# A change to a kernel

A Trainium2 kernel in Tile. Each change is traced through the code before it is run; then its result is given, and at the end why.

## The inputs

From the reference program:

~~~python
D_MODEL = 1024
BATCH = 1
SEQ = 256
DEPTH = 2
CTX_LEN = 256
GRID_W = 64
N_MIXERS = 2
D_FF = 4 * D_MODEL
S5_GROUP_CH = 16
S5_GROUPS = D_MODEL // S5_GROUP_CH
S5_STATE = 64
S5_DT_MIN = 1e-3
S5_DT_MAX = 1e-1
GDN_KEY_HEADS = 8
GDN_VALUE_HEADS = 16
GDN_HEAD_DIM = 128
GDN_QK_DIM = GDN_KEY_HEADS * GDN_HEAD_DIM
GDN_V_DIM = GDN_VALUE_HEADS * GDN_HEAD_DIM
GDN_CHUNK = 64
GDN_CONV = 5
GDN_IN_DIM = 2 * GDN_QK_DIM + 2 * GDN_V_DIM + 4 * GDN_VALUE_HEADS
N_S5_LAYERS = (DEPTH + 1) // 2
N_GDN_LAYERS = DEPTH // 2
NORM_EPS = 1e-6
kernel_name = 'hybrid_s5_gated_deltanet_dit'
~~~

The reference program's inputs, by name, type and shape:

~~~text
x: float32 [1, 256, 1024]
c: float32 [1, 1024]
ctx: float32 [1, 256, 1024]
c_ctx: float32 [1024]
ada_w: float32 [2, 1024, 6144]
ada_b: float32 [2, 6144]
norm1_w: float32 [2, 1024]
norm2_w: float32 [2, 1024]
mlp_w1: float32 [2, 1024, 4096]
mlp_w2: float32 [2, 4096, 1024]
s5_lam_re: float32 [1, 2, 64, 64]
s5_lam_im: float32 [1, 2, 64, 64]
s5_log_dt: float32 [1, 2, 64]
s5_b_re: float32 [1, 2, 64, 64, 16]
s5_b_im: float32 [1, 2, 64, 64, 16]
s5_c_re: float32 [1, 2, 64, 16, 64]
s5_c_im: float32 [1, 2, 64, 16, 64]
s5_d: float32 [1, 1024]
s5_w_glu: float32 [1, 1024, 2048]
gdn_w_in: float32 [1, 1024, 6208]
gdn_conv_w: float32 [1, 5, 4096]
gdn_a_log: float32 [1, 2, 16]
gdn_dt_bias: float32 [1, 2, 16]
gdn_onorm_w: float32 [1, 128]
gdn_w_out: float32 [1, 2048, 1024]
final_norm_w: float32 [1024]
~~~

## The kernel

This version passes the check below. Parts that the changes do not touch are left out, as marked.

~~~python
from contextlib import ExitStack
import numpy as np
import concourse.bass as bass
import concourse.tile as tile
from concourse import mybir
from concourse._compat import with_exitstack
F32 = mybir.dt.float32
F32R = mybir.dt.float32r
F16 = mybir.dt.float16
BF16 = mybir.dt.bfloat16
AF = mybir.ActivationFunctionType
OP = mybir.AluOpType
class Clock:
# ... lines 14 to 19 left out
        self.step = 0.0
# ... lines 21 to 30 left out
    def region(self, ap):
        lo = ap.offset
# ... lines 33 to 40 left out
    def access(self, ap):
        T = ap.tensor
# ... lines 43 to 45 left out
        if T.name not in self.slot:
            s = self.slots.setdefault(tag, [0.0] * max(1, T.tag_meta.bufs))
            n = min(range(len(s)), key=s.__getitem__)
            if self.fill:
                n = self.turn[tag] = (self.turn.get(tag, n - 1) + 1) % len(s)
            self.slot[T.name] = (s, n, max(s[n], self.first.get(tag, 0.0)) if self.fill else s[n])
            self.fresh.append(tag)
        return self.slot[T.name][2]
    def ready(self, ap):
        t = self.access(ap)
        lo, hi = self.region(ap)
        for a, b, e, *_ in self.wr.get(ap.tensor.name, ()):
# ... lines 58 to 60 left out
    def later(self, ap, eng):
        t = 0.0
        lo, hi = self.region(ap) if eng != "tensor" else (0, 1 << 30)
        for L in (self.wr, self.rd):
            for x in L.get(ap.tensor.name, ()):
# ... lines 66 to 68 left out
    def probe(self, eng, ready, cost=0.03):
# ... lines 70 to 74 left out
        return max(self.t.get(eng, 0.0), ready), None
    def place(self, eng, ready, cost):
# ... lines 77 to 81 left out
        else:
            t = self.t.get(eng, 0.0)
# ... lines 84 to 103 left out
    def follow(self, start, ins):
        L, late = self.log, start - self.window
        if self.prio <= self.urgent:
            L.append((max(start, L[-1][0]) if L else start, ins.name))
# ... lines 108 to 110 left out
        if L and L[0][0] <= late:
            self.tc.add_manual_dep(ins, L[0][1], mybir.DependencyInfo(mybir.DependencyClass.NoSync, mybir.DependencyReason.DATA),
                                   reason="follow")
    def shift(self, d):
# ... lines 115 to 120 left out
        for s in self.slots.values():
# ... lines 122 to 126 left out
    def rate(self, t):
        return 1 if self.ticks.get(int(t / self.TICK) - 1, 0) >= 3060 else 2
    def count(self, a, b, n):
        i, j = int(a / self.TICK), int(b / self.TICK)
        f = (min(b, (i + 1) * self.TICK) - a) / (b - a)
        self.ticks[i] = self.ticks.get(i, 0) + n * f
        if j > i:
            self.ticks[j] = self.ticks.get(j, 0) + n * (1 - f)
    def issue(self, eng, op, args, kw):
        aps = [a for a in list(args) + list(kw.values()) if hasattr(a, "tensor") and hasattr(a, "ap")]
        if not aps:
            return 0, 0
        out = [aps[0]] + ([kw["accum_out"]] if kw.get("accum_out") is not None else [])
        ins = [a for a in aps if not any(a is o for o in out)]
# ... lines 141 to 143 left out
        start = max([self.ready(a) for a in ins] + [self.access(o) for o in out] + [self.later(o, eng) if self.fill else 0.0 for o in out])
        if not self.fill:
            start = max(start, self.t.get(eng, 0.0))
        if eng == "sync":
            size = n * aps[0].ap[0][1] * 4
            self.t[eng] = max(self.t.get(eng, 0.0), start) + 0.6
            end = max(self.t.get("dma", 0.0), start + 1.3) + size / 360e3
            self.t["dma"] = end
            end += 0.7
        else:
            if not self.fill:
                if eng == "tensor":
                    four = ins[0].dtype == F32
# ... lines 157 to 159 left out
                    p0, np_ = out[0].offset // self.row(out[0]) % 128, aps[0].ap[0][1]
# ... lines 161 to 178 left out
            else:
                psum = any(bass.MemoryType.PSUM in str(x.space) for x in ins)
                extra = sum(hasattr(kw.get(k), "ap") for k in ("scale", "bias"))
                if eng == "tensor":
                    four = ins[0].dtype == F32
                    slow = self.rate(start)
                    p0, np_ = out[0].offset // self.row(out[0]) % 128, aps[0].ap[0][1]
                    cols = range(p0 // 32, min(4, (p0 + np_ + 31) // 32))
                    kind = str(ins[0].dtype)
# ... lines 188 to 193 left out
                    self.count(start, end, n * passes * ins[0].ap[0][1] / 128)
# ... lines 195 to 197 left out
                elif eng == "vector":
                    flat = op == "tensor_copy" or op == "tensor_scalar" and not psum
                    cost = (66 - 4 * psum + n * (6 if op == "reciprocal" else 0.5 if flat and not psum else 1)) / 960
                    if op in ("tensor_scalar",) or op == "scalar_tensor_tensor":
                        cost += 0.06 * any(hasattr(x, "ap") for x in ([args[2]] if len(args) > 2 else []) + [kw.get("scalar")])
# ... lines 203 to 214 left out
        for a in ins:
# ... lines 216 to 218 left out
        self.step = max(self.step, end)
        return start, end - lat if eng != "sync" else self.t[eng]
class Engine:
    def __init__(self, eng, name, clock):
        self.eng, self.name, self.clock = eng, name, clock
    def __getattr__(self, op):
# ... lines 225 to 227 left out
        def call(*args, **kw):
# ... lines 229 to 234 left out
            if c.window is not None and self.name == "tensor" and c.prio is not None:
                c.follow(p[0], r.ins)
# ... lines 237 to 241 left out
        self.nc, self.clock = nc, Clock()
        self.clock.tc = tc
# ... lines 244 to 257 left out
class Task:
    def __init__(self, gen, prio=0, after=(), eng="tensor"):
        self.gen, self.prio, self.after, self.eng = gen, prio, [a for a in after if a], eng
        self.end, self.ready, self.gate = None, 0.0, None
        self.held = False
def drive(clock, tasks, grain=0.25, until=None):
    live = [t for t in tasks if t.end is None]
    while live and not (until and all(t.end is not None for t in until)):
        best = None
        for t in live:
            if any(d.end is None for d in t.after) or t.held or (t.gate and t.gate.free == 0):
                continue
            start = max([t.ready] + [d.end for d in t.after])
            start = clock.probe(t.eng, start)[0] if clock.fill and t.eng != "sync" else max(start, clock.t.get(t.eng, 0.0))
            key = (int(start / grain), t.prio)
            if best is None or key < best[0]:
                best = (key, t)
        assert best, "no step can go on"
        t = best[1]
        clock.step = 0.0
        clock.prio = t.prio
        try:
            r = next(t.gen)
            t.gate = r if isinstance(r, Slots) else None
            t.held = r is HOLD
            if r is HOLD:
                continue
            for o in live:
                o.held = False
            if not t.gate:
                t.ready = clock.step if r is None else r
        except StopIteration:
            t.end = t.ready = max(t.ready, clock.step)
            live.remove(t)
            for o in live:
                o.held = False
    clock.prio = None
    clock.base = clock.tc.cur_priority = clock.base + 400000
    return live
# ... lines 297 to 370 left out
NW = 5
NC0 = 8
class K:
    def __init__(self, ctx, tc, ins, outs):
        self.tc, self.nc, self.I, self.O = tc, Timed(tc), ins, outs
        self.clock = self.nc.clock
# ... lines 377 to 379 left out
        self.dram = self.pool(ctx, "dram", 1, space=bass.MemoryType.DRAM)
# ... lines 381 to 390 left out
    def pin(self, ins):
        return self.tc.keep_in_program_order(ins)
# ... lines 393 to 401 left out
        cc = pool.tile([128, 8, 2], F32, name="cc")
        nc.sync.dma_start(cc, self.I["cc"])
        th = pool.tile([128, 8, 2], F32, name="cth")
        nc.scalar.activation(th, cc, AF.Tanh, scale=0.5)
        nc.vector.scalar_tensor_tensor(th, th, 1.0, cc, op0=OP.add, op1=OP.mult)
# ... lines 407 to 411 left out
    def ada_load(self, l, b, room=()):
        nc = self.nc
        room = list(room)
# ... lines 415 to 425 left out
    def ada(self, l, b, pool):
# ... lines 427 to 429 left out
        for kt in range(8):
# ... lines 431 to 434 left out
            while len(self.aw.get((l, b), ())) < 2 * kt + 2:
                yield HOLD
            ws = self.aw[l, b][2 * kt:2 * kt + 2]
            yield ws[1][2]
            for q in range(4):
                nc.tensor.matmul(acc[32 * q:32 * q + 32, :], self.crep[:, kt].rearrange("p a b -> p (a b)"),
                                 ws[q // 2][0][:, q % 2 * 512:q % 2 * 512 + 512], start=kt == 0, stop=False, skip_group_check=True)
            if kt == 6:
                nc.tensor.matmul(acc, self.ident, bias, start=False, stop=False, skip_group_check=True)
            for _, ring, _ in ws:
# ... lines 445 to 456 left out
        src = tp.rearrange("p (q v j s r) -> p v j q s r", q=4, v=2, j=2, s=2)
        for v in range(2):
            dst = self.mcol[l][:, 2 * b + v].rearrange("p s (j q) -> p j q s", j=2)
            nc.scalar.copy(dst, src[:, v, :, :, :, 0])
# ... lines 461 to 472 left out
    def s5_powers(self, lam):
        nc = self.nc
        W = 64
        n = [0]
        room = self.U.rearrange("p a b -> p (a b)")
        def t():
            n[0] += 1
            k = 1792 + W * (n[0] % 36)
            return room[:, k:k + W]
        lr, li, ld = lam[:, 0], lam[:, 1], lam[:, 2]
        V = nc.vector
        def tt(a, b, op, o=None):
            o = t() if o is None else o
            V.tensor_tensor(o, a, b, op=op)
            return o
        def ts(a, s1, o1, s2=None, o2=None):
            o = t()
            if s2 is None:
                V.tensor_scalar(o, a, s1, None, op0=o1)
            else:
                V.tensor_scalar(o, a, s1, s2, op0=o1, op1=o2)
            return o
        def exp_parts(x):
            th = t()
            nc.scalar.activation(th, x, AF.Tanh, scale=1.0 / 16)
            den = ts(th, -1.0, OP.mult, 1.0, OP.add)
            r = t()
            V.reciprocal(r, den)
            return th, r
        def exp_of(x):
            th, r = exp_parts(x)
            e = t()
            V.scalar_tensor_tensor(e, th, 1.0, r, op0=OP.add, op1=OP.mult)
            for _ in range(3):
                e = tt(e, e, OP.mult)
            return e
        dt = exp_of(ld)
        zr, zi = tt(lr, dt, OP.mult), tt(li, dt, OP.mult)
        th, r = exp_parts(zr)
        magic = 12582912.0
        k = ts(zi, 0.15915494309189535, OP.mult)
        k = ts(k, magic, OP.add)
        k = ts(k, magic, OP.subtract)
        ang = zi
        for c in (6.28125, 1.9353032112121582e-03, 4.574386e-09):
            a2 = t()
            V.scalar_tensor_tensor(a2, k, -c, ang, op0=OP.mult, op1=OP.add)
            ang = a2
        ang = ts(ang, 3.1415925, OP.min, -3.1415925, OP.max)
        neg = ts(ang, -1.0, OP.mult)
        aabs = tt(ang, neg, OP.max)
        carg = ts(aabs, -1.0, OP.mult, 1.5707963267948966, OP.add)
        sn, cs, sh = t(), t(), t()
        nc.scalar.activation(sn, ang, AF.Sin)
        nc.scalar.activation(cs, carg, AF.Sin)
        nc.scalar.activation(sh, ang, AF.Sin, scale=0.5)
        mag, em = t(), t()
        V.scalar_tensor_tensor(mag, th, 1.0, r, op0=OP.add, op1=OP.mult)
        V.scalar_tensor_tensor(em, th, 2.0, r, op0=OP.mult, op1=OP.mult)
        for _ in range(3):
            mag = tt(mag, mag, OP.mult)
# ... lines 534 to 540 stand in the diff
        def cmul(out, x, y, j):
            p, q = [room[:, 896 * k:896 * k + 896].rearrange("p (j r w) -> p j r w", j=7, r=2) for k in range(2)]
            b = lambda c: y[:, c].unsqueeze(1).unsqueeze(1).to_broadcast([128, j, 2, W])
            V.tensor_tensor(p[:, 0:j], x, b(0), op=OP.mult)
            V.tensor_tensor(q[:, 0:j], x, b(1), op=OP.mult)
            V.tensor_tensor(out[:, :, 0], p[:, 0:j, 0], q[:, 0:j, 1], op=OP.subtract)
            V.tensor_tensor(out[:, :, 1], p[:, 0:j, 1], q[:, 0:j, 0], op=OP.add)
# ... lines 548 to 553 stand in the diff
        V.scalar_tensor_tensor(mr2, s2, -2.0, mr, op0=OP.mult, op1=OP.add)
# ... lines 555 to 575 stand in the diff
        nc = self.nc
        for comp in range(2):
            n = (0, 3, 1, 2)[signs[comp]]
            for g2 in range(2):
                o = out[:, comp].rearrange("p l d (h g) -> p l d h g", h=2)[:, :, :, g2]
                m = src[:, :, comp].rearrange("p l (d b g) -> p l d b g", d=2, b=8)[:, :, :, b]
                first, last = comp == 0 and g2 == 0, comp == 1 and g2 == 1
                nc.tensor.matmul(o, self.sel[:, g2, 64 * n:64 * n + 128], m, start=first, stop=last, skip_group_check=True)
    def s5_x(self):
        self.X = [p.tile([128, 2, 2, 32, 32], F32, name=f"X{s}") for s, p in enumerate((self.mid, self.long))]
        self.Wslots, self.Cslots, self.Hslots = Slots(NW), Slots(NC0), Slots(2)
        self.Sslots = Slots(4)
        self.ebx = {}
        self.Tslots = Slots(NTS)
        self.Vt, self.W0, self.W, self.C0, self.bcB, self.bcC = {}, {}, {}, {}, {}, {}
    def mul_bc(self, eng, out, tmp, e, bc, rev):
        n = tmp.shape[2]
        for h in range(0, 8, n):
            def pv(k):
                v = e[:, k]
                st = v.ap[1][0]
                return bass.AP(tensor=v.tensor, offset=v.offset + (7 - h if rev else h) * st,
                               ap=[list(v.ap[0]), [1, 8], [-st if rev else st, n], [0, 16]])
            bb = lambda k: bc[:, k].unsqueeze(2).to_broadcast([128, 8, n, 16])
            o = out[:, :, h:h + n]
            eng.tensor_tensor(tmp, pv(0), bb(0), op=OP.mult)
            eng.tensor_tensor(o, pv(1), bb(1), op=OP.mult)
            eng.tensor_tensor(o, o, tmp, op=OP.add)
    def s5_wload(self, b):
        bc = self.bcB[b] = self.early.tile([128, 2, 2, 8, 16], F32, name="bcB", bufs=2)
        self.nc.sync.dma_start(bc, self.I["bc"][b, 0])
    def s5_we(self, b):
        yield from self.Hslots.take()
        if b:
            self.s5_wload(b)
        eb = self.ebx[b] = self.bank("ebx", "hold", bufs=2)[:, 0:256].rearrange("p (k l d g) -> p k l d g", k=2, l=8, d=2)
        self.expand(eb, self.eb, b, (0, 1))
        yield
    def s5_w(self, b):
        nc = self.nc
        E = self.early
        bc, eb = self.bcB.pop(b), self.ebx.pop(b)
        W0 = self.W0[b] = self.mid.tile([128, 2, 9, 16], F32, name=f"W0{b}")
        nc.gpsimd.memset(W0[:, :, 8], 0.0)
        for d in range(2):
            yield from self.Wslots.take()
            tmp = self.bank("wtmp", "scan", bufs=1).rearrange("p (g t c) -> p g t c", g=8, t=4)
            W = self.W[b, d] = E.tile([128, 8, 8, 16], F32, name="W", bufs=NW)
            self.mul_bc(nc.vector, W, tmp, eb[:, :, :, d], bc[:, :, d], d == 0)
            nc.scalar.copy(W0[:, d, 0:8], W[:, :, 7 if d == 0 else 0])
            if d:
                self.Hslots.give()
            yield self.clock.t["vector"]
    def s5_in(self, b):
        nc = self.nc
        for d in range(2):
            Sin = []
            for q in range(2):
                yield from self.Sslots.take()
                tp = self.bank("sint")
                for i in range(4):
                    nc.tensor.transpose(tp[:, i * 128:i * 128 + 128], self.W[b, d][:, 4 * q + i].rearrange("p a b -> p (a b)"), self.ident)
                s = self.early.tile([128, 4, 128], F32, name="Sin", bufs=4)
                nc.scalar.copy(s.rearrange("p a b -> p (a b)"), tp)
                Sin.append(s)
                if q:
                    self.Wslots.give()
                    yield
                else:
                    yield self.clock.t["tensor"]
            xp = self.bank("xin")
            xv = xp.rearrange("p (r g c) -> p r g c", r=2, g=4)
            for ri in range(2):
                for gi in range(4):
                    for g2 in range(2):
                        g8 = g2 * 4 + gi
                        nc.tensor.matmul(xv[64 * g2:64 * g2 + 64, ri, gi], Sin[g2][:, gi, ri * 64:ri * 64 + 64],
                                         self.U[:, 8 * b + g8], start=(ri == 0 and gi == 0), stop=(ri == 1 and gi == 3),
                                         skip_group_check=True)
            C, L = [x[:, :, d, :, 4 * b:4 * b + 4].rearrange("p r c g -> p r g c") for x in self.X]
            if d == 0:
                nc.scalar.copy(C[:, :, :, 1:32], xv[:, :, :, 0:31])
                nc.scalar.copy(L, xv[:, :, :, 31:63])
            else:
                nc.scalar.copy(C[:, :, :, 0:31], xv[:, :, :, 1:32])
                nc.scalar.copy(L[:, :, :, 0:31], xv[:, :, :, 33:64])
                nc.scalar.copy(L[:, :, :, 31:32], xv[:, :, :, 0:1])
            self.Sslots.give()
            self.Sslots.give()
            yield self.clock.t["tensor"]
    def s5_vload(self, b, late):
        bc = self.bcC[b] = late.tile([128, 2, 2, 8, 16], F32, name="bcC", bufs=2)
        self.nc.sync.dma_start(bc, self.I["bc"][b, 1])
    def s5_v(self, b, Vv, eng, late):
        nc = self.nc
# ... lines 671 to 677 stand in the diff
        self.Vt[b] = Vv
        C0 = self.C0[b] = late.tile([128, 2, 8, 16], F32, name="C0", bufs=NC0)
        nc.scalar.activation(C0, bc[:, 0], AF.Identity, scale=self.nsg)
        for d in range(2):
            tmp = (self.bank("vtmpd", "scan", bufs=1).rearrange("p (g t c) -> p g t c", g=8, t=4) if dve else
                   late.tile([128, 8, 8, 16], F32, name="vtmp", bufs=1))
            self.mul_bc(eng, Vv[:, d], tmp, ec[:, :, :, d], bc[:, :, d], d == 1)
            if d == 0 and b < 7 and not dve:
                self.s5_vload({4: 7}.get(b, b + 1), late)
            if d and dve:
                self.Hslots.give()
            yield
    def s5_k(self, p, late):
        nc = self.nc
        fl = lambda v: v.rearrange("p a b -> p (a b)")
        yield from self.Tslots.take()
        strip = late.tile([128, 2, 480], F32, name="strip", bufs=NTS)
        for e in range(2):
            b = 2 * p + e
            Vv, W0, C0 = self.Vt[b], self.W0[b], self.C0[b]
            sp = self.bank("strip")
            for gg in range(2):
                for n in range(5):
                    for q in range(4):
                        g8 = 2 * q + gg
                        w = lambda d: fl(W0[:, d, g8:g8 + 2])
                        c0, c1, l, r = ((0, 7, w(1), fl(Vv[:, 1, g8, 1:8])), (7, 8, w(1), C0[:, 1, g8]), (7, 8, w(0), C0[:, 0, g8]),
                                        (7, 8, self.ident[:, 32 * q:32 * q + 32], self.dm[:, 2 * b + gg]),
                                        (8, 15, w(0), fl(Vv[:, 0, g8, 0:7])))[n]
                        nc.tensor.matmul(sp[32 * q:32 * q + 32, gg * 240 + c0 * 16:gg * 240 + c1 * 16], l, r,
                                         start=gg == 0 and n == 0, stop=gg == 1 and n == 4, skip_group_check=True)
            self.Cslots.give()
            nc.scalar.copy(strip[:, e], sp[:, 0:480])
            yield self.clock.t["tensor"] if e == 0 else None
        kd = self.dram.tile([16, 4, 960], F32, name=f"kd{p}")
        for q in range(4):
            nc.scalar.dma_start(kd[:, q], fl(strip[32 * q:32 * q + 16]))
        self.Tslots.give()
# ... lines 716 to 724 stand in the diff
            yp = self.bank("yl")
            for s in range(2):
                for gg in range(2):
                    for q in range(4):
                        o = 256 * s + 128 * gg
                        nc.tensor.matmul(yp[32 * q:32 * q + 32, o:o + 128], self.U[:, 8 * b + 2 * q + gg, 32 * s:32 * s + 32],
                                         Kt[:, q, e, gg], start=s == 0 and gg == 0, stop=s == 1 and gg == 1, skip_group_check=True)
            nc.scalar.copy(self.yT[:, b], yp)
            if e:
                self.Kslots.give()
            yield self.clock.t["tensor"] if e == 0 else None
    def s5_xn(self):
        nc = self.nc
        flat = [x.rearrange("p a b c d -> p (a b c d)") for x in self.X]
        xt = flat[0].rearrange("p (s t f) -> p s t f", s=2, t=2)
        xn = flat[1].rearrange("p (g s t c) -> p g s t c", g=64, s=2, t=2)
        for s, src in ((0, "ctx"), (1, "x")):
            for q in range(4):
                nc.sync.dma_start(xt[32 * q:32 * q + 32, s], self.I[src].rearrange("(c q t) f -> q c t f", q=4, t=2)[q])
                yield
        ss = self.row.tile([128, 4], F32, name="ss4")
        for s in range(2):
            for t in range(2):
                nc.scalar.activation(xn[:, :, s, t], xt[:, s, t].rearrange("p (g c) -> p g c", c=16), AF.Square,
                                     accum_out=ss[:, 2 * s + t:2 * s + t + 1])
        r = self.rpow(ss, 4, 1.0 / D)
        for s in range(2):
            for t in range(2):
                nc.scalar.activation(xn[:, :, s, t], xt[:, s, t].rearrange("p (g c) -> p g c", c=16), AF.Identity,
                                     scale=r[:, 2 * s + t:2 * s + t + 1])
        yield
        for q in range(4):
            nc.vector.transpose(self.U[:, 16 * q:16 * q + 16].rearrange("p g c -> p (g c)"),
                                xn[:, 16 * q:16 * q + 16].rearrange("p g s t c -> p (g s t c)"))
        nc.gpsimd.memset(self.X[0][:, :, 0, 0], 0.0)
        nc.gpsimd.memset(self.X[0][:, :, 1, 31], 0.0)
        yield
    def s5_u(self, pool):
        nc = self.nc
        mc = self.mcol[0]
        sc = pool.tile([128, 2, 2, 8], F32, name="sc")
        nc.vector.scalar_tensor_tensor(sc[:, 0], mc[:, 1], 1.0, self.vecs[:, 0:8].unsqueeze(1).to_broadcast([128, 2, 8]),
                                       op0=OP.add, op1=OP.mult)
        nc.vector.tensor_copy(sc[:, 1], mc[:, 0])
        ex = pool.tile([128, 2, 2, 8, 8], F32, name="ex", tag="ex")
        m8 = self.consts[:, C_M8:C_M8 + 8]
        nc.vector.tensor_tensor(ex.rearrange("p a s d g -> p (a s d) g"), sc.rearrange("p a s d -> p (a s d)").unsqueeze(2).to_broadcast([128, 32, 8]),
                                m8.unsqueeze(1).to_broadcast([128, 32, 8]), op=OP.mult)
        mp = self.bank("mod5")
        nc.tensor.matmul(mp[:, 0:256], self.consts[:, C_R:C_R + 128], ex.rearrange("p a s d g -> p (a s d g)"), start=True, stop=True)
        md = pool.tile([128, 2, 64, 2], F32, name="md", tag="ex")
        nc.scalar.copy(md.rearrange("p a g s -> p a s g"), mp[:, 0:256].rearrange("p (a s g) -> p a s g", a=2, s=2))
        yield
        for q in range(4):
            uv = self.U[:, 16 * q:16 * q + 16].rearrange("p g (s c) -> p g s c", s=2)
            for k in range(2):
                m = md[:, k, 16 * q:16 * q + 16]
                mv = bass.AP(tensor=m.tensor, offset=m.offset + 1, ap=[list(m.ap[0]), [2, 16], [-1, 2], [0, 32]])
                (nc.gpsimd if k else nc.vector).tensor_tensor(uv, uv, mv, op=OP.add if k else OP.mult)
            yield
    def s5_scan(self, lo, hi):
        V = self.nc.vector
        for n in range(lo, hi):
            def at(n, swap=False):
# ... lines 789 to 791 left out
                return bass.AP(tensor=v.tensor, offset=v.offset + cs * n + (rs if swap else 0),
                               ap=[list(v.ap[0]), [-rs if swap else rs, 2], [ds + cs * (31 - 2 * n), 2], [1, 32]])
            for k in range(2):
                V.tensor_tensor(self.sm[:, k], at(n, k == 1), self.a8[:, k], op=OP.mult)
# ... lines 796 to 798 left out
    def s5_out(self, b, s):
        nc = self.nc
        Hs = self.late.tile([128, 2, 2, 4, 32], F32, name="Hs", bufs=NHS)
        for ri in range(2):
            for g2 in range(2):
                src = self.X[s][g2 * 64:g2 * 64 + 64, ri, :, :, 4 * b:4 * b + 4].rearrange("p d c g -> p d g c")
                (nc.vector.tensor_copy if (s and g2) else nc.scalar.copy)(Hs[ri * 64:ri * 64 + 64, :, g2], src)
# ... lines 806 to 818 left out
        src = yp[:, 0:256]
        t = self.late.tile([128, 256], F32, name="yg", bufs=2)
        if s:
            src = self.yT[:, b, cols]
            nc.vector.tensor_tensor(src, yp[:, 0:256], self.yT[:, b, cols], op=OP.add)
        y = t.rearrange("p (l g c) -> p l g c", l=8, g=2)
        nc.scalar.activation(y, src.rearrange("p (g l c) -> p l g c", g=2, l=8), AF.Gelu_apprx_tanh)
# ... lines 826 to 849 left out
class Stream:
    def __init__(self, k, eng):
        self.k, self.eng, self.todo, self.out = k, eng, [], []
    def pull(self, n=1, pin=False):
        for src, shape in self.todo[:n]:
            self.out.append(self.k.wsplit(src, shape, self.eng, pin))
        del self.todo[:n]
    def get(self, n):
        self.pull(n - len(self.out)) if len(self.out) < n else None
        r, self.out = self.out[:n], self.out[n:]
        return r
class K2(K):
    def wsplit(self, src, shape, eng, pin=False):
        nc = self.nc
        raw = self.wraw.tile([128, 1024], F32, name="wraw", tag="wraw")
        nc.sync.dma_start(raw, src)
# ... lines 866 to 909 left out
    def norm_tile(self, pool, xt, l, vec, sc, s, hh, hl, t):
        nc = self.nc
        xn = pool.tile([128, 1024], F32, name="xn", bufs=2)
        ss = self.row.tile([128, 1], F32, name="ss")
        nc.scalar.activation(xn, xt, AF.Square, accum_out=ss)
        r = self.rpow(ss, 1, 1.0 / D)
        nc.vector.tensor_scalar(xn, xt, r, None, op0=OP.mult)
        for half, eng in enumerate((nc.gpsimd, nc.vector)):
            tp = self.bank("ntp", "aux", bufs=self.naux)
            self.norm_cols(pool, tp, xn, None, (sc, self.mcol[l][:, vec]), s, (hh, hl), t, half, eng)
# ... lines 920 to 935 left out
    def w_load(self, blocks):
        self.raws = []
        for src, *how in blocks:
            yield from self.wslot.take()
            raw = self.wraw.tile([128, 1024], F32, name="wraw", tag="wraw")
            self.nc.sync.dma_start(raw, src)
# ... lines 942 to 964 left out
    def y_split(self, s, b):
        nc = self.nc
        cols = slice(256 * s, 256 * s + 256)
        src = self.yT[:, b, cols].rearrange("p (t c) -> p t c", t=8)
        nat = lambda v: v[:, b, cols].rearrange("p (c t) -> p t c", t=8)
        nc.scalar.copy(nat(self.yh), src)
        nc.vector.tensor_tensor(nat(self.yl), src, nat(self.yh).bitcast(F32), op=OP.subtract)
# ... lines 972 to 1001 left out
    def mlp(self, pool, hh, hl, xr, gate, order, done):
# ... lines 1003 to 1006 left out
        def second(g, h1):
            h1h, h1l = h1
            ws = self.stream.get(4)
            for t in order:
                for dh in range(2):
                    ps = self.bank("w2")
                    for ft in range(4):
                        wh, wl = ws[ft]
# ... lines 1015 to 1024 left out
        for g in range(8):
            ws = self.stream.get(4)
# ... lines 1027 to 1029 left out
            def first(ft, s):
# ... lines 1031 to 1034 left out
                for dt in range(8):
                    wh, wl = ws[dt // 2]
# ... lines 1037 to 1059 left out
        V = self.nc.vector
# ... lines 1061 to 1065 left out
        y, z = [pool.tile([128, 1024], F32, name=f"{n}{t}") for n in ("fy", "fz")]
        ss = self.row.tile([128, 2], F32, name="ss2")
        m, r = [self.row.tile([128, 1], F32, name=n) for n in ("ms1", "rstd1")]
        for h in range(2):
            c = slice(512 * h, 512 * h + 512)
            self.half_squares(xl[t], y, ss, h)
            nc.vector.tensor_tensor(z[:, c], xl[t][:, c], self.fw[:, c], op=OP.mult)
            self.half_mean(ss, m, h)
        nc.gpsimd.tensor_tensor(r, m, self.mhalf[:, 0:1], op=OP.pow)
        for h in range(2):
            c = slice(512 * h, 512 * h + 512)
            if h == 0:
                nc.scalar.activation(y[:, c], z[:, c], AF.Identity, scale=r)
            else:
                nc.vector.tensor_scalar(y[:, c], z[:, c], r, None, op0=OP.mult)
            nc.sync.dma_start(self.O[t * 128:t * 128 + 128, c], y[:, c])
def s5_phase(ctx, k):
    nc = k.nc
    with ExitStack() as cs:
        ck, ce = ExitStack(), ExitStack()
        k.ps = cs.enter_context(k.tc.tile_pool(name="ps5", bufs=4, space=bass.MemoryType.PSUM))
        k.mid = mid = k.pool(ck, "mid", 1, side="right")
        k.long = k.pool(cs, "long", 1)
        V57 = [k.long.tile([128, 2, 8, 8, 16], F32, name=f"V{b}") for b in (5, 6)]
        room = [v.rearrange("p d g t c -> p (d g t c)")[:, 1024 * n:1024 * n + 1024] for v in V57 for n in range(2)]
        k.U = mid.tile([128, 64, 64], F32, name="U")
        k.s5_x()
        k.ec = {}
        k.dm = mid.tile([128, 16, 16], F32, name="dm")
        k.nsg = mid.tile([128, 1], F32, name="nsg")
        def ecs(b):
            if b in VD:
                yield from k.Hslots.take()
                p = k.ec[b] = k.bank("ecx", "hold", bufs=2)[:, 0:256].rearrange("p (k l d g) -> p k l d g", k=2, l=8, d=2)
                k.expand(p, k.pw, b, (2, 3))
                yield
                return
            p = k.bank("ecx")[:, 0:256]
            k.expand(p.rearrange("p (k l d g) -> p k l d g", k=2, l=8, d=2), k.pw, b, (2, 3))
            k.ec[b] = mid.tile([128, 2, 8, 2, 8], F32, name="ec", bufs=3)
            nc.scalar.copy(k.ec[b].rearrange("p a b c d -> p (a b c d)"), p)
            yield
        def vgen(b):
            Vv = V57[b - 5] if b in (5, 6) else k.V7 if b == 7 else k.long.tile([128, 2, 8, 8, 16], F32, name=f"V{b}")
            yield from k.s5_v(b, Vv, nc.vector if b in VD else nc.gpsimd, mid)
        def seq(*gens):
            for g in gens:
                yield from g
        T = Task
        VD = (5, 6)
        NV = 7
        we, ws, ins, V, Kk, outs = [], [], [], {}, {}, []
        k.early = E = k.pool(ce, "early", 1)
        k.ada_init(mid)
        lam = E.tile([128, 3, 64], F32, name="lam")
        nc.sync.dma_start(lam, k.I["lam"])
# ... lines 1122 to 1128 stand in the diff
        nc.sync.dma_start(k.vecs, k.I["vecs"])
        s5d = mid.tile([128, 16], F32, name="s5d")
        nc.sync.dma_start(s5d, k.I["s5d"])
        for _ in range(3):
            next(ld)
        xg = k.s5_xn()
        for _ in range(8):
            next(xg)
        nc.gpsimd.memset(k.nsg[0:64], 1.0)
        nc.gpsimd.memset(k.nsg[64:128], -1.0)
        nc.gpsimd.tensor_tensor(k.dm, k.consts[:, C_MD:C_MD + 16].unsqueeze(1).to_broadcast([128, 16, 16]),
                                s5d.unsqueeze(2).to_broadcast([128, 16, 16]), op=OP.mult)
        k.s5_powers(lam)
        more = [(0, 1), (0, 2)]
        lds = T(seq(ld, *(k.ada_load(l, b) for l, b in more)), 0, [], "sync")
        a0 = T(k.ada(0, 0, mid), 0, [], "tensor")
        a1 = T(seq(*(k.ada(l, b, mid) for l, b in more)), 9, [a0], "tensor")
        xn = T(xg, 1, [], "vector")
        u = T(k.s5_u(mid), 2, [a0, xn], "vector")
        for b in range(8):
# ... lines 1149 to 1165 stand in the diff
        k.yT = k.late.tile([128, 8, 512], F32, name="yT")
        k.ktp = k.pool(ck, "kt", 1, side="right", reuse_waits="tile")
        k.Kslots.free = NKT
        scan = [T(k.s5_scan(0, 31), 0, [], "vector"), T(k.s5_scan(31, 63), 0, [], "vector")]
        scan[0].after += ins
        scan[1].after = [scan[0]]
        for b in range(NV, 8):
            V[b] = T(vgen(b), 1, [V[4], Ec[b]], "gpsimd")
        for p in range(NV // 2, 4):
            Kk[p] = T(k.s5_k(p, mid), 2, [V[2 * p + 1]], "tensor")
        for b in range(8):
            outs.append(T(k.s5_out(b, 0), 1, [Kk[b // 2], scan[0]] + outs[-1:], "tensor"))
        rest = drive(k.clock, rest + scan + [V[b] for b in range(NV, 8)] + [Kk[p] for p in range(NV // 2, 4)] + outs,
                     until=outs + [a1, lds])
        ck.close()
        res = k.pool(ctx, "res", 1, side="right", reuse_waits="tile")
        xr = [res.tile([128, 1024], F32, name=f"xr{t}") for t in range(4)]
        for t in range(4):
            nc.sync.dma_start(xr[t], k.I["ctx" if t < 2 else "x"][t % 2 * 128:t % 2 * 128 + 128])
        cg = ctx.enter_context(ExitStack())
        k.glu_init(k.pool(cg, "glu", 1, side="right", reuse_waits="tile"), xr)
        blocks = [(k.I["w_glu"][cg, t], (2, 512)) for s in range(2) for cg in range(4) for t in range(4)]
        ld, sp = T(k.w_load(blocks), 0, [], "sync"), T(k.w_split(blocks), 0, [], "scalar")
        ys = [[], []]
        for b in range(8):
            ys[0].append(T(k.y_split(0, b), 0, [], "scalar"))
        for b in range(8):
            outs.append(T(k.s5_out(b, 1), 1, [Kk[b // 2], scan[1]] + outs[-1:], "tensor"))
            ys[1].append(T(k.y_split(1, b), 0, [outs[-1]], "scalar"))
        glu = T(k.glu(0, k.late), 4, [], "tensor")
        rest = drive(k.clock, rest + outs + ys[0] + ys[1] + [glu, ld, sp], until=ys[1] + [glu])
    return xr, cg, rest
NEG = -1e30
M_INC, M_U, M_A, M_ID, M_OFF, M_G, NCONST2 = 0, 128, 256, 896, 960, 1024, 1026
NPR, NT, NQK, NCH, NHI, NRB, LZ = 1, 2, 4, 3, 2, 3, 2
NEARLY = 10
MS = (0, 1, 1, 0, 2, 3, 3, 2)
GDN0 = 803.4465179647354
def host_consts2():
    c = np.zeros((128, NCONST2), np.float32)
    p = np.arange(128) % 64
    J, I = p[:, None], np.arange(64)[None, :]
    for d in range(2):
        c[:, M_INC + 64 * d:M_INC + 64 * d + 64] = np.where((I >= J, I <= J)[d], 0.0, NEG)
        a, b = (J, I) if d == 0 else (I, J)
        c[:, M_U + 64 * d:M_U + 64 * d + 64] = (I == J) | ((a % 2 == 0) & (b == a + 1))
        i, j = (J, I) if d == 0 else (I, J)
        for n, s in enumerate((2, 4, 8, 16, 32)):
            m = (i // (2 * s) == j // (2 * s)) & (i % (2 * s) >= s) & (j % (2 * s) < s)
            o = M_A + 64 * (5 * d + n)
            c[:, o:o + 64] = m | (I == J)
    c[:, M_ID:M_ID + 64] = I == J
    c[:, M_OFF:M_OFF + 64] = -1.0 * (I != J)
    r = np.arange(128)
    c[:, M_G] = np.where(r % 32 >= 16, 0.0, np.where(r < 64, -1.0, 1.0))
    c[:, M_G + 1] = (r % 32 < 16) & (r >= 64)
# ... lines 1222 to 1226 left out
class K3(K2):
    def gdn_init(self, pool):
        nc, V, G = self.nc, self.nc.vector, self.nc.gpsimd
# ... lines 1230 to 1234 left out
        self.onh = P.tile([128, 1], F32, name="on")
# ... lines 1236 to 1247 left out
        V.tensor_scalar(self.cw, self.cw, 0.5, None, op0=OP.mult)
        V.tensor_scalar(self.onh, self.onh, 0.5, None, op0=OP.mult)
# ... lines 1250 to 1263 left out
    def swapped(self, x, h, d, n):
        v = x[h, 1, d]
        ms = x.ap[1][0]
        return bass.AP(tensor=v.tensor, offset=v.offset, ap=[list(v.ap[0]), [2 * ms, 2], [-ms, 2], [1, n]])
    def gdn_gates(self, tmp, o):
        nc, V, G = self.nc, self.nc.vector, self.nc.gpsimd
# ... lines 1270 to 1287 left out
        V.tensor_scalar(z, e, 2.0, None, op0=OP.add)
        V.reciprocal(z, z)
        V.tensor_tensor(z, z, e, op=OP.mult)
        V.tensor_tensor(z2, z, z, op=OP.mult)
# ... lines 1292 to 1296 left out
        V.scalar_tensor_tensor(q, r, 2.0, z, op0=OP.add, op1=OP.mult)
        V.scalar_tensor_tensor(q, s, 0.0, q, op0=OP.max, op1=OP.add)
# ... lines 1299 to 1301 left out
        V.tensor_scalar(ea, ea, 1.0, None, op0=OP.add)
        V.tensor_tensor(ea, ea, gm, op=OP.mult)
        V.tensor_tensor(co, gs, ea, op=OP.subtract)
        lg = e
        V.tensor_scalar(lg, q, co, None, op0=OP.mult)
# ... lines 1307 to 1309 left out
        for d in range(2):
# ... lines 1311 to 1313 left out
            f = lambda x: x[r] if d == 0 else bass.AP(tensor=x.tensor, offset=x[r].offset + 511, ap=[list(x[r].ap[0]), [-1, 512]])
            V.tensor_tensor_scan(f(GR), f(m), f(lg), 0.0, op0=OP.mult, op1=OP.add)
        self.grd = self.dram.tile([2, 16, 512], F32, name="grd")
        for d in range(2):
            for h2 in range(2):
                r = 64 + 32 * d + h2
                dst = bass.AP(tensor=self.grd.tensor, offset=self.grd.offset + 8192 * d + 64 * h2, ap=[[1024, 8], [128, 8], [1, 64]])
# ... lines 1321 to 1348 left out
        for par in range(2):
            h = slice(64 * par, 64 * par + 64)
            for eo in range(2):
                d = eo ^ par
                src = lambda x: self.swapped(x, h, 1, 16) if d else pr(x[h, :, 0])
                V.tensor_copy(pr(self.egs[h, :, eo]), src(gn))
                V.tensor_tensor(pr(self.vsc[h, :, eo]), pr(glv[h, :, eo, d]), src(self.gp), op=OP.subtract)
# ... lines 1356 to 1379 left out
    def conv_silu(self, st, ct, lat_only, out):
        nc, V = self.nc, self.nc.vector
# ... lines 1382 to 1403 left out
        for k in range(lat_only, 2):
            x, a = (latv(acc), latv(th)) if k else (ctxv(acc), ctxv(th))
            o = seg(out[:, 256 * (k - lat_only):256 * (k - lat_only) + 256])
            for par in range(2):
                ow = bass.AP(tensor=o.tensor, offset=o.offset + 192 * par, ap=[list(o.ap[0]), [128 - 256 * par, 2], [1, 64]])
# ... lines 1409 to 1413 left out
    def post_qk(self, p, q, st, ps):
        nc, V = self.nc, self.nc.vector
        W = self.gw
        nb, name = (4, 2)[q], "kq"[q]
        if q:
            fc = W.tile([128, 256], F32, name="qc", bufs=1)
        else:
            yield from self.fslot.take()
            fc = W.tile([128, 512], F32, name="kc", tag="fc")
# ... lines 1423 to 1426 left out
        kn = st[name + "n"] = W.tile([128, nb, 128], F32, name=name + "n", bufs=1 if q else NQK)
# ... lines 1428 to 1431 left out
        ss = W.tile([128, nb], F32, name=name + "ss")
        rs = W.tile([128, nb], F32, name=name + "rs")
        sq = W.tile([128, 128], F32, name="sq", bufs=1)
        for b in range(nb):
            nc.scalar.activation(sq, kn[:, b], AF.Square, accum_out=ss[:, b:b + 1])
        V.tensor_scalar(ss, ss, EPS, None, op0=OP.add)
# ... lines 1438 to 1447 left out
        kt = st[name + "t"] = W.tile([128, 2 * nb, 64], F32, name=name + "t", bufs=NQK)
        nc.scalar.copy(kt.rearrange("p a b -> p (a b)"), tp[:, 0:nb * 128])
        yield
    def prep_kk(self, p, st):
        nc, V = self.nc, self.nc.vector
        W = self.gw
# ... lines 1454 to 1463 left out
        kks = st["kks"] = W.tile([128, 4, 64], F32, name="kks")
        V.tensor_tensor(kks, kk[:, 0:256].rearrange("p (a b) -> p a b", a=4), self.c2[:, M_OFF:M_OFF + 64].unsqueeze(1).to_broadcast([128, 4, 64]), op=OP.mult)
        kqs = st["kqs"] = W.tile([128, 2, 64], F32, name="kqs")
        nc.scalar.copy(kqs.rearrange("p a b -> p (a b)"), kk[:, 256:384])
        yield
    def post_v(self, p, h2, st, ps):
        nc, V = self.nc, self.nc.vector
        W = self.gw
        yield from self.fslot.take()
        vc = W.tile([128, 512], F32, name="vc", tag="fc")
        yield from self.conv_silu(ps, 16 + 2 * p + h2, False, vc)
        vs = st["vs", h2] = W.tile([128, 4, 128], F32, name=f"vs{h2}", bufs=NRB)
# ... lines 1476 to 1482 left out
        nc, V = self.nc, self.nc.vector
# ... lines 1484 to 1490 left out
    def gdn_t(self, p, d, st):
        nc, V, G = self.nc, self.nc.vector, self.nc.gpsimd
        W, B, c2 = self.gw, self.gb, self.c2
# ... lines 1494 to 1498 left out
        X = B.tile([128, 512], F32, name="X")
        for h in halves:
            src = bass.AP(tensor=self.grd.tensor, offset=self.grd.offset + (8 * d + p) * 1024 + 2 * h.start,
                          ap=[[0, 64], [256, 4], [1, 128]])
            nc.sync.dma_start(X[h].rearrange("p (m e) -> p m e", m=4), src)
# ... lines 1504 to 1512 left out
        ibd = st["ibd", d] = W.tile([128, 2, 2, 64], F32, name=f"ibd{d}", bufs=NRB)
# ... lines 1514 to 1531 left out
        for n in range(5):
            T = B.tile([128, 512], F16, name="T", tag=f"T{d}", bufs=1)
# ... lines 1534 to 1537 left out
            A = B.tile([128, 512], F16, name="A", tag=f"A{d}", bufs=1)
# ... lines 1539 to 1554 left out
        E = B.tile([128, 512], F16, name="E", tag=f"A{d}", bufs=1)
        V.scalar_tensor_tensor(B8(E), B8(ep), 1024.0, self.id1k.unsqueeze(1).to_broadcast([128, 8, 64]), op0=OP.mult, op1=OP.add)
        yield
        wp = tb("wp")
        quad(wp, E, U)
# ... lines 1560 to 1563 left out
        quad(wp, E, U1)
        u = W.tile([128, 512], F32, name=f"ub{d}", bufs=NRB)
# ... lines 1566 to 1568 left out
    def gdn_chain(self, p, h2, st):
        nc, V = self.nc, self.nc.vector
        W = self.gw
# ... lines 1572 to 1577 left out
        new = lambda name, shape, bufs=1: W.tile(shape, F32, name=f"{name}{x}", bufs=bufs)
# ... lines 1579 to 1640 left out
    def gdn_read(self, p, st, heads=(0, 1), keep=None):
        nc, V = self.nc, self.nc.vector
        W = self.gw
        n = len(heads)
        oss = W.tile([128, n, 2], F32, name="oss")
        on = W.tile([128, n, 2, 128], F32, name="onb", bufs=1)
# ... lines 1647 to 1661 left out
        for i, h2 in enumerate(heads):
            yo = W.tile([128, 256], F32, name="yo", bufs=1)
# ... lines 1664 to 1675 left out
    def placed(self, v, m):
        return bass.AP(tensor=v.tensor, offset=v.offset + 128 * m, ap=[list(v.ap[0]), [64 * (2 * (m ^ 1) + 1 - 2 * m), 2], [1, 64]])
# ... lines 1678 to 1689 left out
            o = self.gw.tile([128, 256], F32, name="of", tag="fc")
# ... lines 1691 to 1703 left out
    def gdn_result(self, pool, sc, h1):
        nc, V = self.nc, self.nc.vector
# ... lines 1706 to 1711 left out
        def added(t, dh):
            x = self.xl[t][:, cols(dh)]
            self.pin(V.tensor_tensor(x, x, m[t, dh], op=OP.add))
            self.half_squares(self.xl[t], xn[t], ss[t], dh)
# ... lines 1716 to 1719 left out
        xn = [pool.tile([128, 1024], F32, name="xn", bufs=2) for _ in range(2)]
# ... lines 1721 to 1758 left out
    def gdn_phase(self, tmp, gb, hp, new):
        full, lat = (None,), (1,)
        I, T = self.I, Task
# ... lines 1762 to 1765 left out
        def proj(src, cols, prio, out):
            blocks.append((src, (8, 128)))
# ... lines 1768 to 1840 left out
        self.clock.base = max(self.clock.base, self.clock.tc.cur_priority + 1)
        self.clock.shift(GDN0 - self.clock.t["tensor"])
        self.clock.fill = True
        tasks = drive(self.clock, tasks, until=tt[7] + pj)
        self.clock.window = None
        self.clock.fill = False
# ... lines 1847 to 1852 left out
        self.clock.window = 1.0
        drive(self.clock, tasks)
        self.clock.window = None
        self.stream.out = self.wout
_CHIP = ["x", "ctx", "cc", "ada_w", "ada_b", "vecs", "lam", "bc", "s5d", "sel", "consts", "w_glu", "w1", "w2", "w_in", "w_gate",
         "gcol", "conv", "onorm", "w_out", "fnorm", "consts2"]
@with_exitstack
def tile_backbone(ctx, tc, *args):
    ins = dict(zip(_CHIP, args[:-1]))
    k = K3(ctx, tc, ins, args[-1])
    nc = k.nc
    I = ins
# ... lines 1865 to 1867 left out
    xr, cg, rest = s5_phase(c0, k)
    k.stream = Stream(k, nc.vector)
    cp = ctx.enter_context(ExitStack())
    k.ps = cp.enter_context(k.tc.tile_pool(name="ps0", bufs=5, space=bass.MemoryType.PSUM, reuse_waits="tile"))
# ... lines 1872 to 1875 left out
    with ExitStack() as c2:
# ... lines 1877 to 1888 left out
        drive(k.clock, rest + [glu] + [Task(norm(t), 1, [glu] if t > 1 else [], "vector") for t in range(4)])
# ... lines 1890 to 1895 left out
        def after(t):
# ... lines 1897 to 1901 left out
        k.mlp(p, hh, hl, xr, [g2[1], g2[1], g2[0], g2[0]], (2, 3, 0, 1), after)
# ... lines 1903 to 1905 left out
    k.ps = cp.enter_context(k.tc.tile_pool(name="ps1", bufs=1, space=bass.MemoryType.PSUM, reuse_waits="tile"))
# ... lines 1907 to 1916 left out
    with ExitStack() as c2:
# ... lines 1918 to 1922 left out
        k.ps = c2.enter_context(k.tc.tile_pool(name="ps2", bufs=8, space=bass.MemoryType.PSUM, reuse_waits="tile"))
# ... lines 1924 to 1933 left out
def kernel(**inputs):
# ... lines 1935 to 1940 left out
    for name in _CHIP:
        a = lay[name]
        arrays[f"in_{name}_dram"] = a
        args.append(nc.dram_tensor(f"in_{name}_dram", a.shape, mybir.dt.from_np(a.dtype), kind="ExternalInput").ap())
    args.append(nc.dram_tensor("out_0_dram", _OUTS[0][0], F32, kind="ExternalOutput").ap().rearrange("b s d -> (b s) d"))
# ... lines 1946 to 1949 left out
~~~

## The check

Each version is built for the chip and then run in the instruction-level simulator with its race detector on. The run must end, and the outputs must be finite and agree with the reference within bounds. A version can fail by a data race, a semaphore race, a deadlock, NaN or inf, wrong values, a read of memory that it has not written, or a refusal by the build. The simulator fills memory that was never written with NaN and refuses most reads of bytes that still belong to an earlier tile. Tile gives a tile its slot at its first write; tiles of one tag take their slots in the order in which the code first writes them, while other ready work may be reordered; a deadlock over slots is found when the kernel is built.

## Change 1, to the kernel above

~~~diff
--- before.py
+++ after.py
@@ -534,7 +534,7 @@
             em2 = t()
             V.scalar_tensor_tensor(em2, em, 2.0, em, op0=OP.add, op1=OP.mult)
             em = em2
-        pw = self.pw = self.early.tile([128, 8, 2, W], F32, name="pw")
+        pw = self.pw
         ar, ai = pw[:, 0, 0], pw[:, 0, 1]
         tt(mag, cs, OP.mult, ar)
         tt(mag, sn, OP.mult, ai)
@@ -548,6 +548,7 @@
         cmul(pw[:, 1:2], pw[:, 0:1], pw[:, 0], 1)
         cmul(pw[:, 2:4], pw[:, 0:2], pw[:, 1], 2)
         cmul(pw[:, 4:8], pw[:, 0:4], pw[:, 3], 4)
+        V.tensor_copy(self.p8, pw[:, 7])
         mr = tt(em, cs, OP.mult)
         s2 = tt(sh, sh, OP.mult)
         mr2 = t()
@@ -555,21 +556,21 @@
         den = tt(tt(lr, lr, OP.mult), tt(li, li, OP.mult), OP.add)
         rd = t()
         V.reciprocal(rd, den)
-        eb = self.eb = self.early.tile([128, 8, 2, W], F32, name="eb")
+        eb = self.eb
         x1 = tt(tt(mr2, lr, OP.mult), tt(ai, li, OP.mult), OP.add)
         V.tensor_tensor(eb[:, 0, 0], x1, rd, op=OP.mult)
         x2 = tt(tt(ai, lr, OP.mult), tt(mr2, li, OP.mult), OP.subtract)
         V.tensor_tensor(eb[:, 0, 1], x2, rd, op=OP.mult)
         cmul(eb[:, 1:8], pw[:, 0:7], eb[:, 0], 7)
     def s5_a8(self):
-        V, pw = self.nc.vector, self.pw
+        V, p8 = self.nc.vector, self.p8
         sc = self.bank("scan", "scan", bufs=1)
         self.a8 = sc[:, 0:256].rearrange("p (k r e) -> p k r e", k=2, r=2)
         self.sm = self.long.tile([128, 256], F32, name="scanm").rearrange("p (k r d g) -> p k r d g", k=2, r=2, d=2)
-        V.tensor_copy(self.a8[:, 0, 0], pw[:, 7, 0])
-        V.tensor_copy(self.a8[:, 0, 1], pw[:, 7, 0])
-        V.tensor_scalar(self.a8[:, 1, 0], pw[:, 7, 1], -1.0, None, op0=OP.mult)
-        V.tensor_copy(self.a8[:, 1, 1], pw[:, 7, 1])
+        V.tensor_copy(self.a8[:, 0, 0], p8[:, 0])
+        V.tensor_copy(self.a8[:, 0, 1], p8[:, 0])
+        V.tensor_scalar(self.a8[:, 1, 0], p8[:, 1], -1.0, None, op0=OP.mult)
+        V.tensor_copy(self.a8[:, 1, 1], p8[:, 1])
         self.a8 = self.a8.rearrange("p k r (d g) -> p k r d g", d=2)
         yield
     def expand(self, out, src, b, signs):
@@ -671,7 +672,7 @@
         dve = eng is nc.vector
         yield from self.Cslots.take()
         if dve:
-            self.bcC[b] = self.early.tile([128, 2, 2, 8, 16], F32, name="bcCd", bufs=1)
+            self.bcC[b] = self.early.tile([128, 2, 2, 8, 16], F32, name="bcC", tag="bcB", bufs=2)
             nc.sync.dma_start(self.bcC[b], self.I["bc"][b, 1])
         bc = self.bcC[b]
         ec = self.ec[b]
@@ -716,9 +717,8 @@
         yield
         yield from self.Kslots.take()
         Kt = self.ktp.tile([128, 4, 2, 2, 128], F32, name="Kt", bufs=NKT)
-        for t in range(8):
-            src = bass.AP(tensor=kd.tensor, offset=kd.offset + (7 - t) * 16, ap=[[3840, 16], [240, 16], [1, 128]])
-            nc.sync.dma_start(Kt[16 * t:16 * t + 16].rearrange("p q b g c -> p (q b g) c"), src)
+        src = bass.AP(tensor=kd.tensor, offset=kd.offset + 7 * 16, ap=[[-16, 8], [3840, 16], [240, 16], [1, 128]])
+        nc.sync.dma_start(Kt.rearrange("p q b g c -> p (q b g) c"), src)
         yield
         for e in range(2):
             b = 2 * p + e
@@ -1122,7 +1122,10 @@
         nc.sync.dma_start(k.consts, k.I["consts"])
         ld = k.ada_load(0, 0, room)
         next(ld)
+        k.eb = E.tile([128, 8, 2, 64], F32, name="eb")
         k.sel = E.tile([128, 2, 320], F32, name="sel")
+        k.pw = E.tile([128, 8, 2, 64], F32, name="pw")
+        k.p8 = E.tile([128, 2, 64], F32, name="p8")
         nc.sync.dma_start(k.sel, k.I["sel"].rearrange("p a b c -> p a (b c)"))
         k.s5_wload(0)
         k.s5_vload(0, mid)
@@ -1149,17 +1152,20 @@
             we.append(T(k.s5_we(b), 2, we[-1:], "tensor"))
             ws.append(T(k.s5_w(b), 3, ws[-1:] + we[-1:], "vector"))
             ins.append(T(k.s5_in(b), 4, [ws[b], u] + ins[-2:-1], "tensor"))
-        Ec = []
-        for b in range(8):
-            Ec.append(T(ecs(b), 1, Ec[-1:] + [ws[-1] if b in VD else V.get(b - 3 if b < 7 else 4)], "tensor"))
-            if b >= NV:
-                break
-            V[b] = T(vgen(b), 5, [V.get(b - 1), Ec[b]], "vector" if b in VD else "gpsimd")
+        Ec = {}
+        for b, after in ((0, []), (1, []), (2, []), (3, [0]), (4, [1]), (7, [2])):
+            Ec[b] = T(ecs(b), 1, [Ec.get(b - 1 if b < 7 else 4)] + [V[n] for n in after], "tensor")
+            if b < 5:
+                V[b] = T(vgen(b), 5, [V.get(b - 1), Ec[b]], "gpsimd")
+        for b in VD:
+            Ec[b] = T(ecs(b), 1, [ws[-1], Ec[7 if b == 5 else 5]], "tensor")
+            V[b] = T(vgen(b), 5, [V[b - 1] if b > 5 else None, Ec[b]], "vector")
         a8 = T(k.s5_a8(), 3, [V[6]], "vector")
         k.Kslots = Slots(0)
         for p in range(NV // 2):
             Kk[p] = T(k.s5_k(p, mid), 5, [V[2 * p + 1], u, ws[2 * p + 1]], "tensor")
-        rest = drive(k.clock, [lds, a0, a1, xn, u, a8] + we + ws + ins + Ec + list(V.values()) + list(Kk.values()), until=ins + Ec + [a8, V[5], V[6]])
+        rest = drive(k.clock, [lds, a0, a1, xn, u, a8] + we + ws + ins + list(Ec.values()) + list(V.values()) + list(Kk.values()),
+                     until=ins + list(Ec.values()) + [a8, V[5], V[6]])
         ce.close()
         k.late = k.pool(cs, "late", 1, reuse_waits="tile")
         k.V7 = k.late.tile([128, 2, 8, 8, 16], F32, name="V7")
~~~

### Trace

1. Hunks in order.
   - Powers: `pw = self.pw` and `eb = self.eb` replace tiles made on the spot. `V.tensor_copy(self.p8, pw[:, 7])` is added.
   - `s5_a8` reads `p8` instead of `pw[:, 7]`.
   - `s5_v`: the vector-engine copy of `bcC` moves from tag `bcCd` (bufs=1) to tag `bcB` (bufs=2).
   - `s5_k`: eight loads of `Kt` become one, with a four-entry source pattern whose first step is -16.
   - `s5_phase`: `k.eb`, `k.pw`, `k.p8` are declared around `k.sel`.
   - Task graph: `Ec` is a dict in the order 0, 1, 2, 3, 4, 7, 5, 6. V[5] loses its dependence on V[4], and Ec[7] now hangs on V[2].

2. Do `pw`, `eb` and `p8` exist and get written before their reads? They are created after `next(ld)`, and `k.s5_powers(lam)` comes later in the same function. `pw[:, 7]` is the last row of `cmul(pw[:, 4:8], pw[:, 0:4], pw[:, 3], 4)`, traced directly before the copy. The copy is [128, 2, 64] on both sides, SBUF to SBUF on VectorE. The Trainium skill's VectorE page says a same-engine read-after-write is not made safe by the DRAIN, but these are tile accesses whose semaphores Tile generates. `eb` is written in rows 0 (both parts) and 1..7 before `expand` reads it. This is closed.

3. `s5_a8` views its bank as k=2, r=2, e=64. `p8[:, 0]` and `p8[:, 1]` are [128, 64], so all four writes match. Each has one SBUF input and an fp32 PSUM output, which is legal. `a8` remains in `until`, so it is traced before `ce.close()` frees `early`.

4. Space in `early`: `pw` and `eb` are 8·2·64·4 = 4096 bytes each, as before. `p8` adds 512 bytes and `bcCd` removes 2·2·8·16·4 = 2048. If the tag is shared as written, the pool shrinks by 1536 bytes.

5. Can the shared `bcB` tag deadlock? First writes are B0 (at setup), B1 ... B7 from `s5_we`, then C5 and C6. V[5] follows Ec[5], which follows `ws[-1]`, so every `we` and `ws` is traced before C5. With two slots, C5 reuses B6's slot (readers in `s5_w(6)`) and C6 reuses B7's (readers in `s5_w(7)`). All those readers stand earlier in the code, and none of them waits for C5. No cycle arises. `early` closes only after V[5] and V[6], both in `until`.

6. The `hold` banks. `Hslots` has 2. Each `s5_we` takes one and `s5_w` gives it back at d=1. After `ws[-1]` both are free; Ec[5] and Ec[6] take them, and V[5] and V[6] give them back. The `scan` bank runs `wtmp` (16 uses), `vtmpd` for 5 and 6, then `a8` after V[6]. The order is unchanged.

7. The `ec` tag has bufs=3, and its writes are now 0, 1, 2, 3, 4, 7. Number 3 reuses slot 0 after V[0], number 4 slot 1 after V[1], and number 7 slot 2 after V[2]. The dependencies match the slots exactly. V[7] reads `self.ec[7]` much later from `mid`, which outlives `early`. `bcC` in `mid` goes 0, 1, 2, 3, 4, then 7 loaded inside V[4], and V[7] still follows V[4].

8. V[5] and V[6] write tiles that also hold the ada `room`. Might V[5] now overwrite weights not yet read? `s5_w` needs 16 `Wslots` and has NW = 5; further ones come only from `s5_in`, which follows `u`, which follows `a0`. So `ws[-1]` implies `a0` is traced, and the reads of `room` by `ada(0, 0)` precede. This closes through the slots.

9. Does losing the V[4] edge expose a reader? `Kk[2]` covers b = 4 and 5, and its list is `[V[5], u, ws[5]]`. Formerly V[5] implied V[4]; now nothing explicit does. If V[4] were untraced, `self.Vt[4]` would raise a KeyError, and a half-traced V[4] would leave `Vv[:, 1]` unwritten. The order is then decided by `drive` on the modelled clock. V[0] to V[4] run on gpsimd from the end of the powers, six 1024-element operations each. V[5] waits for 16 `W` rounds of six 512-element vector operations, of which only five can precede `u`, `a0` and the 16 ada weight tiles. `Kk[2]` has priority 5 and also competes for `Tslots` with pairs 0 and 1. V[4] probably comes first, but the gpsimd cost lines are left out, so this stays an open, modest risk.

10. The same loss, together with Ec[7] now hanging on V[2], lets `ce.close()` come before V[3] or V[4] ends. Those use `mid` and `long` only (`bcC`, `vtmp`, `C0`, `V{b}`), not `early`, and remain in `rest` for the next `drive`. `Kk[3]` needs V[6], which `until` guarantees, and V[7].

11. The merged load. For destination partition 16t+i, the old source was offset (7-t)·16 + 3840·i + 240·m + c. The new pattern starts at 112 with steps -16, 3840, 240, 1: 112 - 16t + 3840i + 240m + c. For t=0 it is 112, for t=3 it is 64, for t=7 it is 0. These are the same addresses. The maximum is 112 + 57600 + 3600 + 127 = 61439, the last element of 16·4·960 = 61440, and the minimum is 0. So it stays in bounds.

12. Is its form legal? The source counts are 8·16·16·128 = 262144, and the destination [128, 16, 128] also has 262144 elements, in the same row-major order. The shapes differ in rank, 4 against 3, where every other printed load matches. The SBUF side keeps partitions in dim 0, so the DMA page's warning about later dims stepping partitions is not met. Descriptors are 512-byte runs: 2048 in all, and k = 8 from the slowest dims 8 and 128, giving 256 runs per engine, far under 65,535. The Trainium skill does not say whether a build demands equal shapes or limits the dims of a DMA. A refusal is the main danger here.

13. Ordering of `kd`: four stores by `nc.scalar.dma_start` into one DRAM tile, then the single load. Tile tracks the tile's accesses, and the load covers all four q columns, so it waits for all the stores. The `Kt` reader then waits on one completion.

14. Weighing. No certain fault was found. Ranked by time met: the missing V[4] edge for `Kk[2]` at tracing, then a refusal of the rank-4 source at build. The riskiest new access is the merged `Kt` load; step 11's address identity and step 12's element count close its values, though not its acceptance. The forecast is a pass, held with moderate confidence.

Verdict before the run: it passes the check (chance of passing: 60 in 100).

### Result

The version was refused by the build.

~~~text
ValueError: I-1464: neuron-cc cannot compile the DMA traced at kernel.py:234. Its source access pattern on kd0_1328 is [[-16, 8], [240, 256], [1, 128]] ([step, count] in elements, after Bass reshaped it to match the other side), starting at element 112. Dim 0 has a step of -16, and only a later dim may step backwards through DRAM. Issue one DMA for each step of dim 0, or copy in forward order and reorder afterwards (a matmul with a flipped identity reverses the partitions of finite values).
  line 1954, in kernel: r = _run(nc, [arrays], core_ids=[0])
~~~

## Trying a fix

The build refuses the merged `Kt` load. The message's source starts at element 112, which is `7 * 16`, with steps -16, 240 and 1: `[3840, 16]` and `[240, 16]` have been folded into `[240, 256]`, since 16 * 240 = 3840. Dim 0 is still the new `[-16, 8]`, and dim 0 may not step backwards through DRAM. Step 12 feared the ranks instead. Partition 16t+i must hold the window at (7-t)*16, so t is outermost and descends. Putting i outermost would move SBUF partitions to a later dim; reversing the strip would shrink the 128-element runs to 16. The repair must supply one forward load per t, as the message offers. The other printed `bass.AP` views with negative steps lie on chip, or feed no DMA.

~~~diff
--- before.py
+++ after.py
@@ -718,6 +718,7 @@
         yield from self.Kslots.take()
         Kt = self.ktp.tile([128, 4, 2, 2, 128], F32, name="Kt", bufs=NKT)
-        src = bass.AP(tensor=kd.tensor, offset=kd.offset + 7 * 16, ap=[[-16, 8], [3840, 16], [240, 16], [1, 128]])
-        nc.sync.dma_start(Kt.rearrange("p q b g c -> p (q b g) c"), src)
+        for t in range(8):
+            src = bass.AP(tensor=kd.tensor, offset=kd.offset + (7 - t) * 16, ap=[[3840, 16], [240, 16], [1, 128]])
+            nc.sync.dma_start(Kt[16 * t:16 * t + 16].rearrange("p q b g c -> p (q b g) c"), src)
         yield
         for e in range(2):
~~~

Each load now has positive steps only and starts at 112 - 16t, so all 128 partitions receive the addresses of step 11, in the form the passing kernel used. The first `drive` keeps its trace order, because `Slots(0)` stops every `s5_k` before these loads. Left over are the new tag sharing, the task order and the missing V[4] edge of step 9, none of which the refused run had simulated. A pass is likely. Chance of passing: 84 in 100.

The patched version passed the check.

The run confirms that eight forward loads cure the fault and that the rest of the change passes with them; the patched version was not run on a chip. One load per t is one of the two ways that the message offers, the other being a forward copy reordered afterwards, so the forecast's "must" was too strict. The patch adds no order beyond these loads. It gives up the merged `Kt` load. The forecast's claim that `Slots(0)` stops `s5_k` before the loads rests partly on the left-out class `Slots`. No printed DMA needs the same mend.

## Why change 1 failed

The rule that decides the case comes from the build's message: in a DMA's source pattern, only a later dim may step backwards through DRAM. It concerns form; the addresses were in bounds and equal to the old ones. Before the change, the loop over t kept the reversal in the start offset `(7 - t) * 16`, so every step within a DMA was positive.

On a chip. The build refuses this version, so no program exists and nothing reaches a chip.

The trace in hindsight. Step 12 reached the right line and called a refusal "the main danger here", but asked only about unequal rank and the number of dims. The sign of the first step, which step 11 used in its arithmetic, was never questioned as a matter of legality.

The printed code gave a contrast. The other printed DMA patterns have no negative step, while the backward patterns in `mul_bc` and `s5_scan` keep it in later entries and feed elementwise compute instructions.

Step 12's rank concern was not the reported fault, since the message shows the pattern already reshaped to match the other side. Step 14 named the merged load the riskiest access, left its acceptance open, and still forecast a pass.

Step 9's concern, that `Kk[2]` no longer follows `V[4]` explicitly, applies equally to the patched version, which leaves the task graph alone. That version passed the check.

To carry over. Where a DMA reads DRAM through a hand-built pattern, check the sign of dim 0's step: the build refuses a backward step there, even where every address is right, while by its message a later dim may step backwards.
